# A change to a kernel

A Trainium2 kernel in Tile. Each change is traced through the code before it is run; then its result is given, and at the end why.

## The inputs

From the reference program:

~~~python
D_MODEL = 1024
BATCH = 1
SEQ = 256
DEPTH = 1
MLSTM_HEADS = 4
MLSTM_HEAD_DIM = 256
MLSTM_WIDTH = MLSTM_HEADS * MLSTM_HEAD_DIM
MLSTM_CONV = 4
MLSTM_CHUNK = 64
MOBA_HEADS = 8
MOBA_HEAD_DIM = 128
MOBA_WIDTH = MOBA_HEADS * MOBA_HEAD_DIM
MOBA_BLOCK = 256
MOBA_TOPK = 3
MOBA_Q_CHUNK = 32
NUM_BUCKETS = 32
REL_MAX_DISTANCE = 128
D_FF = 2816
FFN_CONV = 3
ALPHA = (2 * DEPTH) ** 0.25
BETA = (8 * DEPTH) ** -0.25
LN_EPS = 1e-5
SPLIT_SIZES = (MLSTM_WIDTH, MLSTM_WIDTH, MLSTM_WIDTH, MLSTM_WIDTH,
               MLSTM_HEADS, MLSTM_HEADS,
               MOBA_WIDTH, MOBA_WIDTH, MOBA_WIDTH,
               D_MODEL, D_MODEL)
N_IN = 4 * MLSTM_WIDTH + 2 * MLSTM_HEADS + 3 * MOBA_WIDTH + 2 * D_MODEL
MLSTM_V_START = 2 * MLSTM_WIDTH
MLSTM_F_START = 4 * MLSTM_WIDTH + MLSTM_HEADS
MOBA_V_START = 4 * MLSTM_WIDTH + 2 * MLSTM_HEADS + 2 * MOBA_WIDTH
kernel_name = "hybrid_mlstm_moba_convffn_deepnorm"
~~~

The reference program's inputs, by name, type and shape:

~~~text
x: float32 [1, 256, 1024]
w_in: float32 [1, 1024, 9224]
b_in: float32 [1, 9224]
conv_qk: float32 [1, 4, 2048]
mlstm_norm: float32 [1, 1024]
rel_bias: float32 [32, 8]
w_branch_a: float32 [1, 1024, 1024]
w_branch_b: float32 [1, 1024, 1024]
w_out: float32 [1, 1024, 1024]
ln1_g: float32 [1, 1024]
ln1_b: float32 [1, 1024]
w_up: float32 [1, 1024, 5632]
conv_ffn: float32 [1, 3, 5632]
w_down: float32 [1, 2816, 1024]
ln2_g: float32 [1, 1024]
ln2_b: float32 [1, 1024]
~~~

## The kernel

This version passes the check below. Parts that the changes do not touch are left out, as marked.

~~~python
import math
from contextlib import ExitStack
import numpy as np
import concourse.bass as bass
import concourse.tile as tile
from concourse import mybir
from concourse._compat import with_exitstack
F32 = mybir.dt.float32
F32R = mybir.dt.float32r
BF16 = mybir.dt.bfloat16
AF = mybir.ActivationFunctionType
ALU = mybir.AluOpType
PSUM = bass.MemoryType.PSUM
DRAM = bass.MemoryType.DRAM
P = 128
S = 256
D = 1024
KT = D // P
# ... lines 19 to 21 left out
NB = 32
# ... lines 23 to 25 left out
ATT_SCALE = 128.0 ** -0.5
NEG = -1.0e30
LTOE = 384
WCOLS = KT * 264 + 64
# ... lines 30 to 34 left out
def chunk_order():
# ... lines 36 to 45 left out
    assert sum(k == "up" for k, _ in order) == NF and sum(k == "dn" for k, _ in order) == NF // 2
# ... lines 47 to 55 left out
class Kernel:
    def __init__(self, ctx, tc, wst, wif, xt, x, vec, rows, bif, rel, ident, onehot, out):
        self.ctx, self.tc, self.nc = ctx, tc, tc.nc
        self.wst, self.wif_d, self.xt_d, self.x_d, self.vec_d = wst, wif, xt, x, vec
        self.rows_d, self.bif_d, self.rel_d = rows, bif, rel
        self.ident_d, self.onehot_d, self.out = ident, onehot, out
        self.order = chunk_order()
        self.raw, self.w, self.extra, self.summed = {}, {}, {}, {}
        self.evac, self.side_pe, self.side_elem, self.mixed = {}, {}, {}, {}
# ... lines 65 to 71 left out
    def split_into(self, wh, wl, raw):
        self.nc.scalar.copy(wh, raw)
        self.nc.vector.tensor_sub(wl, raw, wh.bitcast(F32))
    def split(self, s):
        for f in self.split_parts(s):
            f()
    def split_parts(self, s):
# ... lines 79 to 88 left out
        e, z, n, _ = odd(*self.order[s])
# ... lines 90 to 96 left out
            self.summed[self.order[s][1] - (NF // 2 - 3)] = s, raw
        return [lambda c=c: self.split_into(*c) for c in cuts]
    def row_sums(self, n):
        s, raw = self.summed[n]
        for k in range(2):
            self.nc.scalar.activation(self.st[0]["r"], raw[:, k * D:(k + 1) * D], AF.Copy,
                                      accum_out=self.sums[:, n, k, 0:1])
    def split_sums(self, n):
        s, _ = self.summed.pop(n)
        a = self.col(s, D)
        wh, wl = (bass.AP(t.tensor, t.offset + D, [list(t.ap[0]), [a, 2], [1, 2]]) for t in self.w[s])
        self.split_into(wh, wl, self.sums[:, n])
    def col(self, s, c):
        e, z, n, _ = odd(*self.order[s])
        return c + (e if c >= 256 else 0) + (z if c >= 2048 - n else 0)
    def mm3(self, ps, ah, al, bh, bl, start, stop, first=None, only=(0, 1, 2)):
        a = (ah if first is None else first, ah, al)
        b = (bh, bl, bh)
        for i in only:
            self.nc.tensor.matmul(ps, a[i], b[i], start=start and i == 0, stop=stop and i == 2)
    def mm_feat(self, s, ps, xh, xl, mid=None):
        wh, wl = self.w.pop(s)
        _, _, n, first = odd(*self.order[s])
        ks = list(range(KT))
        for i, j in enumerate((1, 0) if first and n == P else (0, 1)):
            if i and mid:
                mid()
            js = ks[-1:] + ks[:-1] if first and 256 - n <= j * P else ks
            for k in js:
                a = self.col(s, k * 256 + j * P)
                self.mm3(ps[:, j, :], wh[:, a:a + P], wl[:, a:a + P], xh[:, k, :], xl[:, k, :], k == js[0],
                         k == js[-1])
    def mm_tok(self, s, ps, xh, xl, toks=(0, 1), kouter=False, ks=range(KT), first=None, only=(0, 1, 2),
               ends=(0, KT - 1)):
        todo = [(k, t) for k in ks for t in toks] if kouter else [(k, t) for t in toks for k in ks]
        for k, t in todo:
            c = slice(t * P, (t + 1) * P)
            a = self.col(s, k * 256)
            wh, wl = (w[:, a:a + 256] for w in self.w[s])
            self.mm3(ps[t], xh[:, k, c], xl[:, k, c], wh, wl, k == ends[0], k == ends[1],
                     first if (k, t) == todo[0] else None, only)
    def ps_main(self, name):
        return self.psum.tile([P, 2, 256], F32, tag="mm", name=name, bufs=3)
    def ps_side(self, shape, name):
        return self.psum.tile(shape, F32, tag="sd", name=name, bufs=5)
    def run(self):
        tc, nc, ctx = self.tc, self.nc, self.ctx
        const = ctx.enter_context(tc.tile_pool(name="const", bufs=1))
        self.stream = ctx.enter_context(tc.tile_pool(name="stream", bufs=3))
        self.psum = ctx.enter_context(tc.tile_pool(name="psum", bufs=1, space=PSUM))
        dram = ctx.enter_context(tc.tile_pool(name="dram", bufs=1, space=DRAM))
        self.const = const
        ctx.enter_context(tc.manual_schedule())
        y_cm = tc.tile_pool(name="y", bufs=1, side="right")
        yp = y_cm.__enter__()
        mix_cm = tc.tile_pool(name="mix", bufs=1)
        mp = mix_cm.__enter__()
        self.yp, self.mp = yp, mp
        pre_cm = tc.tile_pool(name="pre", bufs=1)
        self.xp = xp = pre_cm.__enter__()
        warm = xp.tile([P, 512], BF16, name="warm")
        nc.vector.memset(warm, 0.0)
        wps = self.ps_side([P, 512], "warm_ps")
        for i in range(8):
            nc.tensor.matmul(wps, warm[:, :P], warm, start=True, stop=True)
        xraw = xp.tile([P, KT, S], F32, tag="xraw", name="xraw")
        xth = mp.tile([P, KT, S], F32R, name="xth")
        xtl = mp.tile([P, KT, S], F32R, name="xtl")
        self.xth, self.xtl = xth, xtl
        bo = xp.tile([P, D], F32, name="bo")
        self.bvm = mp.tile([P, D], F32, name="bvm")
# ... lines 168 to 175 stand in the diff
        self.sg = {"ga": sga, "gb": yp.tile([P, KT, S], F32, name="sgb")}
        yah, yal = (yp.tile([P, KT * S + 64], F32R, name=n) for n in ("yah", "yal"))
        self.yah, self.yal = (t[:, 0:KT * S].rearrange("p (k s) -> p k s", k=KT) for t in (yah, yal))
        self.ybh = yp.tile([P, KT, S], F32R, name="ybh")
        self.ybl = yp.tile([P, KT, S], F32R, name="ybl")
        self.sigo = sigo = mp.tile([P, 2, D], F32, name="sigo")
        self.ident, self.vec = ident, vec
        raw = [self.stream.tile([P, 2048], F32, tag="raw", name=f"raw{s}", bufs=3) for s in range(2)]
        raw += [self.sg["gb"].rearrange("p k s -> p (k s)"), sigo.rearrange("p k s -> p (k s)")]
        whl = [tuple(self.stream.tile([P, WCOLS], F32R, tag=n, name=f"{n}{s}", bufs=3) for n in ("wh", "wl"))
               for s in (0, 2, 3)]
        whl.insert(1, tuple(t[:, 24:24 + KT * S] for t in (yah, yal)))
        whl[2], whl[3] = (tuple(t[:, 48:48 + KT * 264] for t in whl[s]) for s in (2, 3))
        brow = sga[0:1, :, :].rearrange("p k s -> p (k s)")
        dma = nc.sync.dma_start
        cut = [(k // 4, slice(k % 4 * 512, k % 4 * 512 + 512)) for k in range(KT)]
        pieces = {0: 1, 1: 1, 2: 1, 3: 1, 4: 2, 6: 2}
        for k, (s, c) in enumerate(cut):
            dma(xraw[:, k], self.xt_d[:, k])
            for t in (2, 3, s) if k < 2 else (2, s, 3):
                if t == s:
                    dma(raw[s][:, c], self.wst[s, :, c])
                elif k in pieces:
                    d = slice(k * 256, (k + pieces[k]) * 256)
                    dma(raw[t][:, d], self.wst[t, :, d])
                if t == 3 and k == 0:
                    nc.gpsimd.dma_start(self.wif, self.wif_d)
            if k == 3:
                dma(brow.rearrange("p (a d) -> p a d", a=2), self.rows_d[0:2, :].unsqueeze(0))
# ... lines 205 to 215 stand in the diff
            if k == 0:
                nc.gpsimd.tensor_copy(self.xfirst, xth[:, 0, 0:P])
            n = pieces.get(k, 0)
            d = slice(k * 256, (k + n) * 256)
            if n:
                self.split_into(whl[2][0][:, d], whl[2][1][:, d], raw[2][:, d])
            if k >= 2:
                self.split_into(whl[s][0][:, c], whl[s][1][:, c], raw[s][:, c])
            if k == 0:
                self.split_into(v3[0][:, :, 256:264], v3[1][:, :, 256:264], self.wif)
            if n:
                self.split_into(*(t[:, k:k + n, 0:256] for t in v3),
# ... lines 228 to 246 stand in the diff
                   for n in ("qm", "km", "kb")}
        self.qb = [mp.tile([P, 2, P], d, name=f"qb{n}") for n, d in (("h", F32R), ("l", F32R), ("f", F32))]
        self.kbf = mp.tile([P, 2, P], F32, name="kbf")
        self.vb = [mp.tile([P, S], d, name=f"vb{n}") for n, d in (("h", F32R), ("l", F32R), ("f", F32))]
        self.vmh = mp.tile([P, 2, 258], F32R, name="vmh")
        self.vml = mp.tile([P, 2, 258], F32R, name="vml")
        for j in range(2):
            g.memset(self.vmh[:, j, 256:258].bitcast(F32), 1.0)
            g.memset(self.vml[:, j, 256:258].bitcast(F32), 0.0)
        self.cbuf = mp.tile([P, 2, S + 3], F32, name="cbuf")
        for j in range(2):
            g.memset(self.cbuf[:, j, 0:3], 0.0)
        self.nM = mp.tile([P, S], F32, name="nM")
        self.nMb = mp.tile([P, S], F32, name="nMb")
        self.toe = mp.tile([P, 2, S], F32, name="toe")
        self.cv = {n: mp.tile([P, 2, S], F32, name="cv" + n) for n in ("qm", "km")}
        self.ones4 = xp.tile([4, 2 * S], F32, name="ones4")
        g.memset(self.ones4[:, 0:S], 1.0)
        g.memset(self.ones4[:, S:2 * S], 0.0)
        self.mhalf = const.tile([P, 2], F32, name="mhalf")
        for j in range(2):
            g.memset(self.mhalf[:, j:j + 1], -0.5)
        N = len(self.order)
        self.start_g = {}
        for s, (kind, i) in enumerate(self.order):
# ... lines 272 to 290 stand in the diff
            if s == 10:
                pre_cm.__exit__(None, None, None)
                self.open_att(att_cm.__enter__())
            if s == first["wa"]:
                self.elem_work(s)
                att_cm.__exit__(None, None, None)
                mix_cm.__exit__(None, None, None)
                self.open_post(post_cm.__enter__())
                mg = mg_cm.__enter__()
                self.mgh = mg.tile([P, KT, S], F32R, name="mgh")
                self.mgl = mg.tile([P, KT, S], F32R, name="mgl")
            if s == first["wo"]:
                self.elem_work(s)
                y_cm.__exit__(None, None, None)
                zp = ahead_cm.__enter__()
                for j in range(2):
                    self.extra[first["up"] + j] = tuple(
                        zp.tile([P, 2112], F32R, name=f"ahead{n}{j}") for n in "hl")
            if s == first["up"]:
                self.elem_work(s)
                mg_cm.__exit__(None, None, None)
                self.fp = ffn_cm.__enter__()
                self.fp.tile([P, 24], F32, name="gap")
            late = s == first["up"]
            self.elem_work(s, [] if late else self.split_parts(s + 2))
            self.load(s + 5)
            if s in (first["wo"], first["wo"] + 1):
                self.split(s + 4)
            getattr(self, "step_" + kind)(s, i)
            for f in self.side_pe.pop(s, []):
                f()
            if late:
                self.split(s + 2)
        self.finish()
        ahead_cm.__exit__(None, None, None)
        ffn_cm.__exit__(None, None, None)
        post_cm.__exit__(None, None, None)
    def elem_work(self, s, split=()):
        work = self.evac.pop(s - 1, [])
        work = (list(work) if isinstance(work, (list, tuple)) else [work]) + self.side_elem.pop(s, [])
        work = self.mixed.pop(s, lambda w: w)(work)
        split = list(split)
        for f in work:
            if f is not None:
                f()
            elif split:
                split.pop(0)()
        for f in split:
            f()
    def open_att(self, ap):
        self.ap = ap
        self.pt = [(ap.tile([P, 2, P], F32R, name=f"pth{i}"), ap.tile([P, 2, P], F32R, name=f"ptl{i}"),
                    ap.tile([P, P], F32, name=f"ptf{i}")) for i in range(2)]
    def backward(self, t):
        return bass.AP(t.tensor, t.offset + S - 1, [list(t.ap[0]), [-1, S]])
    def load_band(self, g):
        t = self.table[2 * g:2 * g + 2, 1:S + 1].unsqueeze(0)
        rows = bass.AP(t.tensor, t.offset, [[1, P], *t.ap[1:]])
        self.nc.gpsimd.dma_start(self.toe, rows)
    def step_o(self, whl, bo):
        nc = self.nc
        mm = nc.tensor.matmul
        banks = [[self.ps_side([P, 512], f"ps_o0{t}") for t in "ab"]]
        banks += [[t.rearrange("p a b -> p (a b)")[:, 0:n] for t in (self.ps_main(f"ps_o{c}a"),
                                                                   self.ps_side([P, 2, 256], f"ps_o{c}b"))]
                  for c, n in ((2, 256), (3, 264))]
        self.psg = banks[2]
        def rows(k):
            a, b = (t[:, k % 4 * 512:k % 4 * 512 + 512] for t in whl[k // 4])
            for i, n in ((1, 256), (2, 264), (0, 0)) if k < 2 else ((1, 256), (0, 0), (2, 264)):
                yield (banks[i], *((t[:, k * n:k * n + n] for t in whl[i + 1]) if i else (a, b)))
        for k in range(KT):
            def go(ps, x, w, start, stop):
                for t in range(2):
                    mm(ps[t], x[:, k, t * P:(t + 1) * P], w, start=start and k == 0, stop=stop and k == KT - 1)
# ... lines 366 to 369 left out
        cols = [slice(0, 512), slice(512, 768), slice(768, D)]
        def add(i, t):
            c = cols[i]
            nc.vector.tensor_add(self.sigo[:, t, c], banks[i][t][:, 0:c.stop - c.start], bo[:, c])
        def sig(i):
            so = self.sigo[:, :, cols[i]]
            nc.scalar.activation(so, so, AF.Sigmoid)
        self.o_sums = [lambda i=i, t=t: add(i, t) for i in (2, 1) for t in range(2)]
        self.evac[3] = [lambda t=t: add(0, t) for t in range(2)] + [None, None]
        self.side_elem.setdefault(5, []).extend([lambda i=i: sig(i) for i in range(3)])
    def step_conv(self, s, n, g):
        nc = self.nc
        ps = self.ps_main(f"ps_{n}{g}")
# ... lines 383 to 386 left out
        vec = self.vec
        def tap(t, j):
            c = V_CQK + t * 16 + ct + j
            return vec[:, c:c + 1]
        def taps():
            for j in range(2):
                nc.scalar.activation(buf[:, j, 3:], ps[:, j, :], AF.Identity, bias=vec[:, vb + j:vb + j + 1])
            for j in range(2):
                nc.scalar.activation(cv[:, j, :], buf[:, j, 3:], AF.Copy, scale=tap(3, j))
            for t in (2, 1, 0):
                for j in range(2):
                    nc.vector.scalar_tensor_tensor(cv[:, j, :], buf[:, j, t:t + S], tap(t, j), cv[:, j, :],
                                                   op0=ALU.mult, op1=ALU.add)
        def act():
            for m in ("qm", "km"):
                nc.scalar.activation(self.cv[m], self.cv[m], AF.Silu)
            for m in ("qm", "km"):
                self.split_into(*self.hl[m], self.cv[m])
        self.evac[s] = [taps, None, None, act] if n == "km" else [taps]
    def step_qm(self, s, g, *a):
        self.step_conv(s, "qm", g)
    def step_km(self, s, g, *a):
        self.step_conv(s, "km", g)
    def step_qb(self, s, g, *a):
        ps = self.ps_main(f"ps_qb{g}")
        self.mm_feat(s, ps, self.xth, self.xtl)
        h, l, f = self.qb
        self.evac[s] = lambda: self.split_heads(ps, V_BQB + 2 * g, slice(P, S), h, l, f)
    def step_kb(self, s, g, *a):
        ps = self.ps_main(f"ps_kb{g}")
        self.mm_feat(s, ps, self.xth, self.xtl)
        h, l = self.hl["kb"]
        self.evac[s] = lambda: self.split_heads(ps, V_BKB + 2 * g, slice(0, S), h, l, self.kbf)
    def split_heads(self, ps, voff, part, h, l, f):
        nc = self.nc
        bias = [self.vec[:, voff + j:voff + j + 1] for j in range(2)]
        for j in range(2):
            nc.scalar.activation(h[:, j, :], ps[:, j, part], AF.Identity, bias=bias[j])
        for j in range(2):
            nc.scalar.activation(f[:, j, :], ps[:, j, 0:P], AF.Identity, bias=bias[j])
        for j in range(2):
            nc.vector.scalar_tensor_tensor(l[:, j, :], ps[:, j, part], bias[j], h[:, j, :].bitcast(F32),
                                           op0=ALU.add, op1=ALU.subtract)
    def step_vm(self, s, g, *a):
        nc = self.nc
        ps = self.ps_main(f"ps_vm{g}")
        self.mm_tok(s, [ps[:, 0, :], ps[:, 1, :]], self.xth, self.xtl, first=self.xfirst)
        tmp = self.mp.tile([P, 2, 256], F32, tag="vtmp", name=f"vtmp{g}")
        def add():
            row = self.bvm[:, g * 256:(g + 1) * 256].unsqueeze(1).to_broadcast([P, 2, 256])
            nc.vector.tensor_add(tmp, ps, row)
        def cut():
            self.split_into(self.vmh[:, :, 0:256], self.vml[:, :, 0:256], tmp)
        self.evac[s] = [add, cut]
    def step_vb(self, s, g, *a):
        nc = self.nc
        ps = self.ps_main(f"ps_vb{g}")
        self.mm_tok(s, [ps[:, 0, :], ps[:, 1, :]], self.xth, self.xtl, first=self.xfirst if g == NG - 1 else None)
        h, l, f = self.vb
        def evac():
            self.split_into(h, l, ps[:, 0, :])
            nc.scalar.copy(f, ps[:, 1, :])
        self.evac[s] = evac
    def step_gate(self, s, n, g, voff):
        nc = self.nc
        ps = self.ps_main(f"ps_{n}{g}")
        self.mm_feat(s, ps, self.xth, self.xtl)
        def evac():
            for j in range(2):
                b = self.vec[:, voff + 2 * g + j:voff + 2 * g + j + 1]
                nc.scalar.activation(self.sg[n][:, 2 * g + j, :], ps[:, j, :], AF.Identity, bias=b)
        self.evac[s] = evac
    def step_ga(self, s, g, *a):
# ... lines 460 to 540 stand in the diff
        st = {}
        b = self.start_g[g]
        def row_m():
            nc.sync.dma_start(self.nMb, self.mrows[g:g + 1, :].to_broadcast([P, S]))
        def pe_s():
            qh, ql = self.hl["qm"]
            kh, kl = self.hl["km"]
            pss = self.ps_side([P, 2, S], f"pss{g}")
            for k in range(2):
                self.mm3(pss[:, 1, :], kh[:, k, 0:P], kl[:, k, 0:P], qh[:, k, :], ql[:, k, :], k == 0, k == 1)
            for k in range(2):
                nc.tensor.matmul(pss[:, 0, P:], self.cv["km"][:, k, P:], self.cv["qm"][:, k, P:],
# ... lines 553 to 560 stand in the diff
            a.activation(wt[:, 1:3, :], psw, AF.Exp, bias=self.gcol[:, 0, g:g + 1])
            nc.gpsimd.affine_select(wt[:, 0:2, :], wt[:, 0:2, :], pattern=[[0, 2], [1, P]], base=0,
                                    channel_multiplier=-1, compare_op=ALU.is_ge, fill=0.0)
            st["wt"] = wt
        def el_s():
            sp = st["wt"]
            src = st["pss"].rearrange("p t c -> p (t c)")[:, P:]
            v.scalar_tensor_tensor(sp.rearrange("p t c -> p (t c)"), src, 1.0 / 16.0,
                                   sp.rearrange("p t c -> p (t c)"), op0=ALU.mult, op1=ALU.mult)
            sph = self.ap.tile([P, 3, P], F32R, tag="sph", name=f"sph{g}")
            spl = self.ap.tile([P, 3, P], F32R, tag="spl", name=f"spl{g}")
            a.copy(sph, sp)
            st["sp"] = (sph, spl)
            st["spf"] = sp
        def el_s2():
            sph, spl = st["sp"]
            v.tensor_sub(spl, st["spf"], sph.bitcast(F32))
        def pe_n():
            sph, spl = st["sp"]
            n0 = self.ps_side([P, 258], f"psn0_{g}")
            n1 = self.ps_side([P, 258], f"psn1_{g}")
            vh, vl = self.vmh, self.vml
            self.mm3(n0, sph[:, 1, :], spl[:, 1, :], vh[:, 0, :], vl[:, 0, :], True, True)
            self.mm3(n1, sph[:, 2, :], spl[:, 2, :], vh[:, 0, :], vl[:, 0, :], True, False)
            self.mm3(n1, sph[:, 0, :], spl[:, 0, :], vh[:, 1, :], vl[:, 1, :], False, True)
            st["n"] = (n0, n1)
        def el_n1():
            mv = self.ap.tile([P, 2, 2], F32, tag="mv", name=f"mv{g}")
            den = self.ap.tile([P, 2], F32, tag="den", name=f"den{g}")
            scl = self.ap.tile([P, 2], F32, tag="scl", name=f"scl{g}")
            yt = self.ap.tile([P, 2, S], F32, tag="yt", name=f"yt{g}")
            bs = self.ap.tile([P, 2, 6], F32, tag="bs", name=f"bs{g}")
            n = st["n"]
            T = range(2)
            for t in T:
                v.bn_stats(bs[:, t, :], n[t][:, 0:S])
            for t in T:
                v.tensor_scalar(den[:, t:t + 1], n[t][:, S:S + 1], -1.0, None, op0=ALU.mult)
            for t in T:
                v.scalar_tensor_tensor(den[:, t:t + 1], n[t][:, S:S + 1], self.floor[:, t, g:g + 1], den[:, t:t + 1],
                                       op0=ALU.max, op1=ALU.max)
            for t in T:
                v.bn_aggr(mv[:, t, :], bs[:, t, :])
            v.reciprocal(den, den)
            st["nn"] = mv, den, scl, yt
        def el_n1b():
            mv, den, scl, yt = st["nn"]
            n = st["n"]
            for t in range(2):
                v.scalar_tensor_tensor(yt[:, t, :], n[t][:, 0:S], mv[:, t, 0:1],
                                       self.sigo[:, t, g * S:(g + 1) * S], op0=ALU.subtract, op1=ALU.mult)
                if t == 0:
                    v.tensor_mul(scl, mv[:, :, 1], den)
            v.tensor_mul(scl, scl, den)
            v.tensor_scalar(scl, scl, EPS, None, op0=ALU.add)
            nc.gpsimd.tensor_tensor(scl, scl, self.mhalf, op=ALU.pow)
            st["yt"], st["scl"], st["den"] = yt, scl, den
        def el_n2():
            yt, scl = st["yt"], st["scl"]
            v.tensor_mul(scl, scl, st["den"])
            for t in range(2):
                a.activation(yt[:, t, :], yt[:, t, :], AF.Copy, scale=scl[:, t:t + 1])
        def pe_y():
            psy = self.ps_side([P, 2, S], f"psy{g}")
            for j in range(2):
                for t in range(2):
                    nc.tensor.transpose(psy[:, j, t * P:(t + 1) * P], st["yt"][:, t, j * P:(j + 1) * P], self.ident)
            st["psy"] = psy
        def el_y():
            for j in range(2):
                c = 2 * g + j
                gain = self.vec[:, V_NORM + c:V_NORM + c + 1]
                a.activation(self.yah[:, c, :], st["psy"][:, j, :], AF.Copy, scale=gain)
                v.scalar_tensor_tensor(self.yal[:, c, :], st["psy"][:, j, :], gain, self.yah[:, c, :].bitcast(F32),
                                       op0=ALU.mult, op1=ALU.subtract)
        def pe_l(i):
            qh, ql, qf = self.qb
            kh, kl = self.hl["kb"]
            ps = self.ps_side([P, 2, S], f"psl{g}_{i}")
# ... lines 640 to 648 left out
        def el_l(i):
# ... lines 650 to 654 left out
            toe = self.backward(self.toe[:, i, :])
            seg = ((lg[:, 0, :], ps[:, 0, 0:P], toe[:, P:2 * P]),
                   (lg[:, 1:3, :].rearrange("p t c -> p (t c)"), ps[:, 1, :], toe))
            for t, (o, p, tb) in enumerate(seg):
                v.tensor_tensor_reduce(out=o, in0=p, in1=tb, scale=ATT_SCALE, scalar=-3.0e38, op0=ALU.add, op1=ALU.max,
                                       accum_out=mx[:, t:t + 1])
            v.tensor_scalar(mx, mx, -1.0, None, op0=ALU.mult)
            st["p", i] = lg
            st["m", i] = seg, mx, sm
        def el_e(i):
            seg, mx, sm = st["m", i]
            for t, (o, p, tb) in enumerate(seg):
                a.activation(o, o, AF.Exp, bias=mx[:, t:t + 1], accum_out=sm[:, t:t + 1])
        def el_l2(i):
            seg, mx, sm = st["m", i]
            v.reciprocal(sm, sm)
            for t, (o, p, tb) in enumerate(seg):
                a.activation(o, o, AF.Copy, scale=sm[:, t:t + 1])
        def pe_t(i):
            ps = self.ps_side([P, 3, P], f"pst{g}_{i}")
            for k in range(3):
                nc.tensor.transpose(ps[:, k, :], st["p", i][:, k, :], self.ident)
            st["t", i] = ps
        def el_t(i):
# ... lines 679 to 681 left out
            a.copy(tf, ps[:, 2, :])
        def pe_o():
            ps = self.ps_side([P, 2, S], f"pso{g}")
# ... lines 685 to 694 left out
        def el_o():
            ps = st["o"]
            for i in range(2):
                h = 2 * g + i
                bias = self.vec[:, V_BVB + h:V_BVB + h + 1]
                a.activation(self.ybh[:, h, :], ps[:, i, :], AF.Identity, bias=bias)
                v.scalar_tensor_tensor(self.ybl[:, h, :], ps[:, i, :], bias, self.ybh[:, h, :].bitcast(F32),
                                       op0=ALU.add, op1=ALU.subtract)
        def at(where, k, f):
            where.setdefault(b + k, []).append(f)
        if g:
            at(self.side_elem, 1, lambda: self.load_band(g))
        o = int(g < NG - 1)
        at(self.side_elem, 3 + o, row_m)
        at(self.side_pe, 4 + o, pe_s)
        at(self.side_pe, 4 + o, lambda: pe_l(0))
        at(self.side_pe, 5 + o, lambda: pe_l(1))
        at(self.side_pe, 5 + o, pe_n)
        if o:
            self.mixed[b + 6] = lambda w: [el_w, lambda: el_l(0), w[0], lambda: el_e(0), el_s, lambda: el_l2(0),
                                           el_s2] + w[1:]
        else:
            self.mixed[b + 5] = lambda w: [w[0], el_w, lambda: el_l(0), w[1], lambda: el_e(0), el_s,
                                           lambda: el_l2(0), el_s2] + w[2:]
        if g == 0:
            at(self.side_elem, 6, lambda: self.floor_exp())
        at(self.side_pe, 6 + o, lambda: pe_t(0))
        at(self.side_pe, 6 + o, lambda: pe_t(1))
        self.mixed[b + 6 + o] = lambda w: [lambda: el_l(1), lambda: el_e(1), el_n1] + w + [lambda: el_l2(1), el_n1b]
        at(self.side_pe, 7 + o, pe_y)
        at(self.side_pe, 7 + o, pe_o)
        self.mixed[b + 7 + o] = lambda w: [lambda: el_t(0), el_n2, lambda: el_t(1)] + w
        at(self.side_elem, 8 + o, el_y)
        at(self.side_elem, 8 + o, el_o)
    def open_post(self, pp):
# ... lines 730 to 735 left out
        self.x1h = pp.tile([P, KT, S], F32R, name="x1h")
        self.x1l = pp.tile([P, KT, S], F32R, name="x1l")
    def load_ln_rows(self, i):
        self.lnrow = []
        for j in range(2):
            t = self.pp.tile([P, D], F32, tag=f"lnrow{j}", name=f"lnrow{i}{j}")
            self.nc.gpsimd.dma_start(t, self.rows_d[2 + 2 * i + j:3 + 2 * i + j, :].to_broadcast([P, D]))
            self.lnrow.append(t)
    def step_wa(self, s, c, *a):
        nc = self.nc
        ps = self.ps_main(f"ps_wa{c}")
# ... lines 747 to 752 left out
    def step_wb(self, s, c, *a):
        nc = self.nc
        ps = self.ps_main(f"ps_wb{c}")
        self.mm_feat(s, ps, self.ybh, self.ybl)
        def evac():
# ... lines 758 to 763 left out
            nc.scalar.copy(h, gb)
            nc.vector.tensor_sub(l, gb, h.bitcast(F32))
        self.evac[s] = evac
    def step_wo(self, s, c, *a):
        nc, v = self.nc, self.nc.vector
        if c == 0:
            self.st = [self.ln_tiles(f"1_{t}") for t in range(2)]
            a0 = [self.ps_side([P, 512], f"mix0{h}") for h in range(2)]
            a1 = [self.ps_side([P, 512], "mix10"), self.ps_side([P, 256], "mix11"), self.ps_side([P, 256], "mix12")]
            self.acc = [a0, a1]
            self.dst = [[a0[0][:, 0:256], a0[0][:, 256:512], a0[1][:, 0:256], a0[1][:, 256:512]],
                        [a1[0][:, 0:256], a1[0][:, 256:512], a1[1], a1[2]]]
        w0 = s - c
        def mm(t, cc, ks=range(KT)):
            self.mm_tok(w0 + cc, [self.dst[0][cc], self.dst[1][cc]], self.mgh, self.mgl, toks=(t,), ks=ks)
        def pre(t, cols, bank):
            self.ln_part(self.st[t], self.xtok[:, t, :], self.acc[t][bank], cols)
        if c == 0:
            self.mm_tok(s, [self.dst[0][0], self.dst[1][0]], self.mgh, self.mgl, kouter=True)
# ... lines 783 to 792 left out
        elif c == 2:
# ... lines 794 to 797 left out
            self.side_pe.setdefault(s, []).append(lambda: self.x1_transpose(0, 0))
            self.evac[s] = [lambda: self.x1_split(0, 0)]
        else:
# ... lines 801 to 805 left out
            mm(1, 3, range(5, KT))
# ... lines 807 to 818 left out
    def ln_part(self, st, res, acc, cols):
        v = self.nc.vector
        c = slice(*cols)
        v.scalar_tensor_tensor(st["r"][:, c], res[:, c], ALPHA, acc, op0=ALU.mult, op1=ALU.add)
# ... lines 823 to 829 left out
    def ln_apply(self, out, st, cols):
        self.ln_center(st, cols)
        self.ln_gain(out, st, cols)
    def ln_center(self, st, cols):
        v = self.nc.vector
        for c in cols:
            v.scalar_tensor_tensor(st["r"][:, c], st["r"][:, c], st["mv"][:, 0:1], self.lnrow[0][:, c],
                                   op0=ALU.subtract, op1=ALU.mult)
    def ln_gain(self, out, st, cols):
        v = self.nc.vector
        for c in cols:
            v.scalar_tensor_tensor(out[:, c], st["r"][:, c], st["rs"], self.lnrow[1][:, c],
                                   op0=ALU.mult, op1=ALU.add)
# ... lines 843 to 846 left out
    def x1_transpose(self, t, h):
        ps = self.ps_main(f"ps_t{t}{h}").rearrange("p a b -> p (a b)")
        for k in range(4):
            kk = 4 * h + k
            self.nc.tensor.transpose(ps[:, k * P:(k + 1) * P], self.x1[:, t, kk * P:(kk + 1) * P], self.ident)
# ... lines 852 to 857 left out
    def step_up(self, s, i, *a):
        if i == 0:
            self.hid = {}
            self.pt_up = [self.ps_side([P, 2, S], f"ps_up{j}") for j in range(2)]
        if i < 2:
            ks = list(range(i, KT)) + [0] * i
            for k in ks:
                if i == 0 and k == KT - 1:
# ... lines 866 to 870 left out
            if i == 0:
# ... lines 872 to 875 left out
                self.side_pe.setdefault(s, []).append(trans)
# ... lines 877 to 879 left out
            def copy():
                for j in range(2):
                    self.nc.scalar.copy(tu[:, j], self.pt_up[j])
            def back():
                for j in range(2):
                    ps = self.ps_side([P, 2, S], f"ps_upT{j}")
                    for f in range(2):
                        for t in range(2):
                            self.nc.tensor.transpose(ps[:, f, t * P:(t + 1) * P], tu[:, j, t, f * P:(f + 1) * P],
                                                     self.ident)
                    self.pt_up[j] = ps
            self.evac[s] = copy
# ... lines 892 to 894 left out
        ps = self.ps_main(f"ps_up{i}")
# ... lines 896 to 902 left out
    def up_evac(self, i, get_ps):
        v, act, pp = self.nc.vector, self.nc.scalar, self.fp
        st = {}
        def tap(t, j):
            c = V_CFF + t * 2 * NF + j * NF + i
            return self.vec[:, c:c + 1]
        def conv():
# ... lines 910 to 913 left out
            for t in (1, 0):
                o = 2 - t
                for j in range(2):
                    v.scalar_tensor_tensor(cu[:, j, o:], ps[:, j, :S - o], tap(t, j), cu[:, j, o:],
                                           op0=ALU.mult, op1=ALU.add)
# ... lines 919 to 934 left out
    def step_dn(self, s, d, *a):
        nc = self.nc
        if d == 0:
            self.st = [self.ln_tiles(f"2_{t}") for t in range(2)]
            a0 = [self.ps_side([P, 512], f"ffn0{h}") for h in range(2)]
            a1 = [self.ps_side([P, 512], f"ffn1{h}") for h in range(2)]
# ... lines 941 to 944 left out
            self.quarter = self.ps_side([P, 256], "ffn12")
        d0 = NF // 2 - 3
        def mm(dd, kk, t, ps, cols, fresh=0):
            b = self.col(self.order.index(("dn", dd)), kk * D)
            w = [x[:, b + cols[0]:b + cols[1]] for x in self.w[self.order.index(("dn", dd))]]
# ... lines 950 to 952 left out
        def part(t, q):
            ps, cols = self.acc[t][q]
            self.ln_part(self.st[t], self.x1[:, t, :], ps, cols)
        if d < d0:
            for kk in range(2):
                for t in range(2):
                    for ps, cols in self.acc[t]:
                        mm(d, kk, t, ps, cols)
            self.w.pop(s)
            if d == d0 - 1:
                r = self.st[1]["r"]
                def so_far(q):
                    ps, cols = self.acc[1][q]
                    c = slice(*cols)
                    nc.vector.scalar_tensor_tensor(r[:, c], self.x1[:, 1, c], ALPHA, ps, op0=ALU.mult, op1=ALU.add)
# ... lines 968 to 972 left out
        (p0, c0), (p1, c1) = self.acc[1]
# ... lines 974 to 980 left out
        else:
            if d == d0 + 1:
                for k in ks:
                    mm(*k, 1, p0, c0, 2 * d0)
                def add():
                    r = self.st[1]["r"][:, 0:512]
                    nc.vector.tensor_add(r, r, p0)
                self.evac[s] = [add]
            else:
                for k in ks:
                    mm(*k, 1, p1[:, 0:258], (768, D + 2), 2 * d0)
# ... lines 992 to 1000 left out
    def finish(self):
# ... lines 1002 to 1006 left out
        ps = self.acc[1][1][0]
        lo, mid, hi = slice(0, 512), slice(512, 768), slice(768, D)
        v.tensor_scalar(mean, ps[:, 256:257], total, 1.0 / D, op0=ALU.add, op1=ALU.mult)
        act.activation(junk, r[:, lo], AF.Square, bias=mean, scale=-1.0, accum_out=s0)
        v.scalar_tensor_tensor(r[:, hi], ps[:, 0:256], mean, r[:, hi], op0=ALU.subtract, op1=ALU.add)
        act.activation(junk[:, 0:256], r[:, hi], AF.Square, scale=1.0 / 32.0, accum_out=s1)
        v.scalar_tensor_tensor(c[:, lo], r[:, lo], mean, gain[:, lo], op0=ALU.subtract, op1=ALU.mult)
        g.tensor_scalar(s0, s0, 1.0 / D, EPS, op0=ALU.mult, op1=ALU.add)
        v.tensor_mul(c[:, hi], r[:, hi], gain[:, hi])
# ... lines 1016 to 1021 left out
        for q in (slice(0, 384), slice(384, 768), hi):
            v.scalar_tensor_tensor(c[:, q], c[:, q], rs, bias[:, q], op0=ALU.mult, op1=ALU.add)
# ... lines 1024 to 1039 left out
_INS = ["wst", "wif", "xt", "x", "vec", "rows", "bif", "rel", "ident", "onehot"]
def _buckets(n):
    half = NB // 2
    nf = np.maximum(n, half).astype(np.float32)
    large = half + (np.log(nf / np.float32(half)) / math.log(REL_MAX / half) * (NB - half)).astype(np.int32)
    return np.where(n < half, n, np.minimum(large, NB - 1))
def _layout(w_in, b_in, conv_qk, mlstm_norm, rel_bias, w_branch_a, w_branch_b, w_out, ln1_g, ln1_b, w_up, conv_ffn,
            w_down, ln2_g, ln2_b, x):
    def cols(w, off, n=256):
        return w[:, off:off + n].reshape(KT, P, n).transpose(1, 0, 2).reshape(P, KT * n)
# ... lines 1050 to 1052 left out
    wst = np.empty((len(order), P, 2048), np.float32)
    up = w_up.reshape(KT, P, 2, NF, P)
    for s, (kind, i) in enumerate(order):
# ... lines 1056 to 1061 left out
        elif kind in flat:
            wst[s] = cols(flat[kind], i * 256)
        else:
            wst[s] = cols(w_in, start[kind] + i * 256)
    def col(a):
        return a.reshape(-1, P).T
    vec = np.concatenate(
        [col(b_in[o:o + D]) for o in (O_QM, O_KM, O_QB, O_KB, O_VB, O_GA, O_GB)]
        + [col(conv_qk), col(mlstm_norm), col(ln1_g), col(ln1_b), col(conv_ffn)], axis=1)
    rows = np.stack([b_in[O_O:O_O + D], b_in[O_VM:O_VM + D], ln1_g, ln1_b, ln2_g, ln2_b])
    dist = 255 - np.arange(LTOE)
    onehot = ((np.arange(NB)[:, None] == _buckets(np.maximum(dist, 0))[None, :]) & (dist >= 0)[None, :])
    return {
        "wst": wst,
        "wif": cols(w_in, O_I, 8).reshape(P, KT, 8),
        "xt": x[0].T.reshape(KT, P, S).transpose(1, 0, 2),
        "x": x[0],
        "vec": vec,
        "rows": rows,
        "bif": b_in[O_I:O_I + 8].reshape(1, 8),
        "rel": rel_bias,
        "ident": np.eye(P, dtype=np.float32),
        "onehot": onehot.astype(np.float32),
    }
def kernel(**inputs):
    import concourse.bacc as _bacc
    from concourse.bass_utils import run_bass_kernel_spmd as _run
    inputs = {k: np.asarray(v) for k, v in inputs.items()}
# ... lines 1090 to 1093 left out
    for name in _INS:
        a = np.ascontiguousarray(lay[name])
        arrays[f"in_{name}_dram"] = a
        args.append(nc.dram_tensor(f"in_{name}_dram", a.shape, mybir.dt.from_np(a.dtype), kind="ExternalInput").ap())
    args.append(nc.dram_tensor("out_0_dram", (1, S, D), F32, kind="ExternalOutput").ap())
# ... lines 1099 to 1102 left out
~~~

## The check

Each version is built for the chip and then run in the instruction-level simulator with its race detector on. The run must end, and the outputs must be finite and agree with the reference within bounds. A version can fail by a data race, a semaphore race, a deadlock, NaN or inf, wrong values, a read of memory that it has not written, or a refusal by the build. The simulator fills memory that was never written with NaN and refuses most reads of bytes that still belong to an earlier tile. Tile gives a tile its slot at its first write; tiles of one tag take their slots in the order in which the code first writes them, while other ready work may be reordered; a deadlock over slots is found when the kernel is built. The race detector takes semaphore waits and drains, with what follows from them, as order. Queue order serves between TensorE's matmuls and transposes, except in the row-tile case below; on another engine it does not order a compute instruction's write after an earlier compute instruction's read, whatever the distance. It also counts as data races, when nothing orders them, two engines on one PSUM bank and 32-partition quadrant, reads included; two matmuls from different row tiles of one tiling mode into one bank and quadrant; and two Pool instructions in which different Q7 cores both read or both write the same 16 partitions, the cores being counted from each operand's start partition. A wait on an engine's compute instruction covers its earlier compute instructions. Most reads of SBUF or PSUM bytes last written under another tensor's name are refused, padding included.

## Change 1, to the kernel above

~~~diff
--- before.py
+++ after.py
@@ -168,8 +168,7 @@
         bif = xp.tile([P, 8], F32, name="bif")
         ident = const.tile([P, P], F32, name="ident")
         vec = const.tile([P, NV], F32, name="vec")
-        rel = xp.tile([2 * NB, 8], F32, name="rel")
-        onehot = xp.tile([2 * NB, S], F32, name="onehot")
+        rel = xp.tile([8, NB], F32, name="rel")
         self.wif = xp.tile([P, KT, 8], F32, name="wif")
         self.xfirst = mp.tile([P, P + 16], F32R, name="xfirst")[:, 16:]
         sga = yp.tile([P, KT, S], F32, name="sga")
@@ -205,11 +204,7 @@
                 dma(bif, self.bif_d.to_broadcast([P, 8]))
         nc.gpsimd.partition_broadcast(bo, brow[:, 0:D])
         nc.gpsimd.partition_broadcast(self.bvm, brow[:, D:2 * D])
-        twice = (2, NB)
-        small = [(vec, self.vec_d), (ident, self.ident_d)]
-        for t, d in ((rel, self.rel_d.unsqueeze(0).to_broadcast([*twice, 8])),
-                     (onehot, self.onehot_d[:, 0:S].unsqueeze(0).to_broadcast([*twice, S]))):
-            small.append((t, d))
+        small = [(vec, self.vec_d), (ident, self.ident_d), (rel, self.rel_d.rearrange("b h -> h b"))]
         v3 = [t.rearrange("p (k f) -> p k f", k=KT) for t in whl[3]]
         for k, (s, c) in enumerate(cut):
             self.split_into(xth[:, k], xtl[:, k], xraw[:, k])
@@ -228,19 +223,13 @@
                                 raw[3][:, d].rearrange("p (k f) -> p k f", k=n))
             if k < 2:
                 self.split_into(whl[s][0][:, c], whl[s][1][:, c], raw[s][:, c])
-        both = xp.tile([2 * NB, 8], F32R, name="relhl")
-        oneh = self.ybl.rearrange("p k s -> p (k s)")[0:2 * NB, 0:S]
-        def rel_split():
-            nc.scalar.copy(both, rel)
-            nc.scalar.copy(oneh, onehot)
-            nc.vector.tensor_sub(both[NB:], rel[NB:], both[NB:].bitcast(F32))
         self.step_o(whl, bo)
         for s in range(4, 9):
             if s == 7:
                 self.split(4)
             self.load(s)
             if s < 6:
-                for _ in range(2):
+                for _ in range(2 if s == 4 else 1):
                     dma(*small.pop(0))
         g = nc.gpsimd
         self.hl = {n: (mp.tile([P, 2, S], F32R, name=n + "h"), mp.tile([P, 2, S], F32R, name=n + "l"))
@@ -272,19 +261,20 @@
             if kind == "qm":
                 self.start_g[i] = s
         self.pst = {}
-        self.rel_bias_expand(both, oneh, rel_split)
+        self.table = dram.tile([8, LTOE], F32, name="table")
+        self.mrows = dram.tile([4, S], F32, name="mrows")
         self.gates_schedule(bif)
+        self.gate_sums()
+        self.rel_bias_expand(rel)
         for gi in range(NG):
             self.group_schedule(gi)
-        self.table = dram.tile([8, LTOE], F32, name="table")
-        self.mrows = dram.tile([4, S], F32, name="mrows")
         att_cm = tc.tile_pool(name="att", bufs=1)
         post_cm = tc.tile_pool(name="post", bufs=1)
         mg_cm = tc.tile_pool(name="merged", bufs=1)
         ffn_cm = tc.tile_pool(name="ffn", bufs=1)
         ahead_cm = tc.tile_pool(name="ahead", bufs=1, side="right")
         first = {k: self.order.index((k, 0)) for k in ("wa", "wo", "up")}
-        for f in [self.gate_sums] + self.o_sums:
+        for f in self.o_sums:
             f()
         self.split(5)
         for s, (kind, i) in list(enumerate(self.order))[4:]:
@@ -460,81 +450,76 @@
         self.step_gate(s, "ga", g, V_BGA)
     def step_gb(self, s, g, *a):
         self.step_gate(s, "gb", g, V_BGB)
-    def rel_bias_expand(self, rel, onehot, split):
-        nc = self.nc
-        st = {}
-        def pe():
-            st["ps"] = ps = self.ps_side([8, S], "ps_rel")
-            nc.tensor.matmul(ps, rel, onehot, start=True, stop=True)
-        def elem():
-            ev = self.xp.tile([8, LTOE], F32, name="ev")
-            nc.vector.tensor_scalar(ev[:, P:LTOE], self.backward(st["ps"]), 1.0 / ATT_SCALE, None, op0=ALU.mult)
-            nc.vector.memset(ev[:, 0:P], NEG)
-            nc.gpsimd.dma_start(self.table, ev)
-            self.load_band(0)
-        self.side_elem.setdefault(4, []).append(split)
-        self.mixed[4] = lambda w: w[-1:] + w[:-1]
-        self.side_pe.setdefault(4, []).append(pe)
-        self.side_elem.setdefault(5, []).append(elem)
+    def rel_bias_expand(self, rel):
+        g = self.nc.gpsimd
+        ev = self.xp.tile([8, LTOE], F32, name="ev")
+        g.memset(ev[:, 0:P], NEG)
+        bucket = _buckets(np.arange(S))
+        one = int(np.argmax(bucket[1:] == bucket[:-1]))
+        runs = [(0, one, 0)]
+        for b in range(one, NB):
+            d = np.flatnonzero(bucket == b)
+            runs.append((int(d[0]), int(d[-1]) + 1, b))
+        for lo, hi, b in runs:
+            src = rel[:, b:b + 1].to_broadcast([8, hi - lo]) if lo else rel[:, 0:hi]
+            g.tensor_scalar(ev[:, P + lo:P + hi], src, 1.0 / ATT_SCALE, None, op0=ALU.mult)
+        g.dma_start(self.table, ev)
+        self.load_band(0)
     def gates_schedule(self, bif):
         nc, mp = self.nc, self.xp
         st = {}
-        v = nc.vector
+        v, g = nc.vector, nc.gpsimd
         def e0():
-            gt = mp.tile([P, 2, 8], F32, name="gt")
+            big = mp.tile([P, KT, S], F32, tag="xraw", name="gates")
+            g.memset(big[:, 7, :], 0.0)
+            gt, gx = big[:, 7, 0:P], big[:, 7, P:2 * P]
+            g4 = gt.rearrange("p (t w c) -> p t w c", t=2, w=2)
             for t in range(2):
-                v.tensor_add(gt[:, t, :], self.psg[t][:, 256:264], bif)
-            st["gt"] = gt
-        def p0():
-            ps = self.ps_side([4, 2, S], "ps_gt")
-            for w in range(2):
-                for t in range(2):
-                    nc.tensor.transpose(ps[:, w, t * P:(t + 1) * P], st["gt"][:, t, 4 * w:4 * w + 4], self.ident)
-            st["ps"] = ps
+                v.tensor_add(g4[:, t, :, 0:4], self.psg[t][:, 256:264].rearrange("p (w c) -> p w c", w=2),
+                             bif.rearrange("p (w c) -> p w c", w=2))
+            v.transpose(gx, gt)
+            for j in range(4):
+                src = gx[32 * j:32 * j + 4, :].rearrange("p (t w c) -> p w t c", t=2, w=2)
+                dst = big[0:4, 0:4:3, :].rearrange("p w (t j c) -> p w t j c", t=2, j=4)[:, :, :, j, :]
+                g.tensor_copy(dst, src)
+            st["g"] = G, t1, F, fs, M, nFM = [big[0:4, k, :] for k in range(6)]
+            st["big"] = big
         def e1():
-            ps = st["ps"]
-            big = mp.tile([P, KT, S], F32, tag="xraw", name="gates")
-            fs, t1, F, G, M, nFM, nM = (big[0:4, k, :] for k in range(7))
-            v.tensor_copy(fs, ps[:, 1, :])
+            G, t1, F, fs, M, nFM = st["g"]
             v.scalar_tensor_tensor(t1, fs, -1.0, fs, op0=ALU.mult, op1=ALU.min)
-            st["g"] = fs, t1, F, G, M, nFM, nM
         def e1a():
             t1 = st["g"][1]
             nc.scalar.activation(t1, t1, AF.Exp)
             nc.scalar.activation(t1, t1, AF.Ln, bias=1.0)
         def e1b():
-            fs, t1, F, G, M, nFM, nM = st["g"]
+            G, t1, F, fs, M, nFM = st["g"]
             one = self.ones4[:, 0:S]
             v.scalar_tensor_tensor(fs, fs, 0.0, t1, op0=ALU.min, op1=ALU.subtract)
             v.tensor_tensor_scan(F, one, fs, 0.0, op0=ALU.mult, op1=ALU.add)
         def e1c():
-            fs, t1, F, G, M, nFM, nM = st["g"]
-            v.tensor_sub(G, st["ps"][:, 0, :], F)
+            G, t1, F, fs, M, nFM = st["g"]
+            v.tensor_sub(G, G, F)
             v.tensor_tensor_scan(M, self.ones4[:, S:2 * S], G, 0.0, op0=ALU.max, op1=ALU.max)
         def e1d():
-            fs, t1, F, G, M, nFM, nM = st["g"]
+            G, t1, F, fs, M, nFM = st["g"]
             v.tensor_scalar(self.nM[0:4, :], M, -1.0, None, op0=ALU.mult)
             v.scalar_tensor_tensor(nFM, F, -1.0, M, op0=ALU.mult, op1=ALU.subtract)
-            st.update(G=G, nFM=nFM)
             nc.sync.dma_start(self.mrows, self.nM[0:4, :])
-        def p1():
-            ps = self.ps_side([P, 2, 2, 4], "ps_gc")
-            for w, n in enumerate(("G", "nFM")):
-                for t in range(2):
-                    nc.tensor.transpose(ps[:, w, t, :], st[n][:, t * P:(t + 1) * P], self.ident[0:4, 0:4])
-            st["gc"] = ps
-        def e2():
-            self.gcol = self.const.tile([P, 2, 4], F32, name="gcol")
+        def e1e():
+            big = st["big"]
+            for w, k in enumerate((0, 5)):
+                v.transpose(big[0:32, 1 + w, :], big[0:32, k, :])
+            cols = self.const.tile([P, 2, 2, 4], F32, name="gcol")
+            for j in range(4):
+                src = big[0:32, 1:3, :].rearrange("p w (t j c) -> p w t j c", t=2, j=4)[:, :, :, j, 0:4]
+                g.tensor_copy(cols[32 * j:32 * j + 32], src)
+            self.gcol = cols[:, 0]
             self.floor = self.const.tile([P, 2, 4], F32, name="floor")
-            nc.scalar.copy(self.gcol, st["gc"][:, 0])
-            self.floor_exp = lambda: nc.scalar.activation(self.floor, st["gc"][:, 1], AF.Exp)
+            self.floor_exp = lambda: nc.scalar.activation(self.floor, cols[:, 1], AF.Exp)
         b = self.start_g[0]
         self.gate_sums = e0
-        self.side_pe.setdefault(b, []).append(p0)
         self.mixed[b + 1] = lambda w: w[0:1] + [e1, None, None] + w[1:] + [e1a]
-        self.mixed[b + 2] = lambda w: w + [e1b, None, e1c, None, e1d]
-        self.side_pe.setdefault(b + 5, []).append(p1)
-        self.gate_cols = e2
+        self.mixed[b + 2] = lambda w: w + [e1b, None, e1c, None, e1d, e1e]
     def group_schedule(self, g):
         nc = self.nc
         v, a = nc.vector, nc.scalar
@@ -553,8 +538,6 @@
                                  start=k == 0, stop=k == 1)
             st["pss"] = pss
         def el_w():
-            if g == 0:
-                self.gate_cols()
             wt = self.ap.tile([P, 3, P], F32, tag="wt", name=f"wt{g}")
             psw = self.nMb
             a.activation(wt[:, 0, :], psw[:, P:], AF.Exp, bias=self.gcol[:, 1, g:g + 1])
~~~

### Trace

1. Hunks in order.
- `rel` becomes [8, 32], loaded through `rearrange("b h -> h b")`; the `onehot` tile goes.
- `small` shrinks to 3 entries; `both`, `oneh`, `rel_split` go; pops are 2 at s=4 and 1 at s=5.
- `table` and `mrows` are declared earlier; `gate_sums()` and `rel_bias_expand(rel)` are called directly, before `o_sums`.
- `rel_bias_expand` runs on GpSimd with no PSUM tile `ps_rel`.
- `e0` allocates `big` (tag `xraw`), writes plane 7, uses `v.transpose` and GpSimd copies; `ps_gt` goes.
- `e1`, `e1c` read SBUF in place of PSUM; `e1e` replaces `p1`/`e2`, `ps_gc` goes; `cols` is [P,2,2,4].
- `el_w` loses `gate_cols()`.

2. The `small` list: 3 entries, pops 2+1 = 3. All three DMAs are traced in the `range(4, 9)` loop, ahead of `rel_bias_expand`. The counts agree.

3. The `rel` DMA: source `rel_d` [32, 8] read as [8, 32], last-dimension step 8 elements. The Trainium skill, "DMA: Bandwidth & Descriptors", says a strided last dimension lowers to one descriptor per element and advises against it. Here that is 256 descriptors, far under 65,535. The transposition is on the DRAM side, so the SBUF partition still comes from dim 0. Legal for the chip; whether the builder objects to an element-wise DMA is not shown by the printed lines and stays a risk.

4. Bucket runs. `_buckets` gives n for n<16. n=16 gives 16. With 128 as max distance, n=17 gives 16+int(ln(1.0625)/ln 8 · 16) = 16+int(0.47) = 16. So `one` = 16 and the first run (0,16,0) reads `rel[:, 0:16]` into `ev[:, 128:144]`. n=19 gives int(1.32)=1, n=21 gives 2, n=24 gives 3; each later bucket spans a ratio 8^(1/16) = 1.139, more than two integers, so `d` is never empty. Bucket 31 ends at 255, so `hi`=256 and `ev` ends at 384 = LTOE. With the memset of 0:128, all 384 columns are written before `g.dma_start(self.table, ev)`.

5. Does the table keep its meaning? Old: `ps[h, j]` = rel[bucket(255-j)], read backward, so `ev[128+d]` = rel[bucket(d)]/ATT_SCALE. New: `ev[128+d]` = `rel[h, bucket(d)]`/ATT_SCALE. Same values. `load_band(0)` reads `table` after its DMA write, a traced dependency, and `self.toe` is allocated before the call.

6. GpSimd neighbours on `ev`: every operand starts at partition 0 with 8 partitions, so core 0 handles each. No two cores meet there. All operands are SBUF.

7. Slot of tag `xraw` (pool `pre`, bufs=1): `big` is first written by `g.memset(big[:, 7, :], 0.0)`, which needs `xraw` released. Its readers are the `split_into(xth[:, k], xtl[:, k], xraw[:, k])` calls, all traced earlier and not dependent on later GpSimd work. In the old code `e0` also ran at this point. No cycle forms.

8. `e0` layout. `gt` column = t·64 + w·32 + c. The adds write c 0:4 from `psg[t][:, 256+4w+c]` on VectorE, one PSUM input. The other columns hold the zeros. `v.transpose(gx, gt)` works in 32×32 blocks (the Trainium skill, "VectorE: DVE Perf Modes"): `gx[32j+c, (t,w)·32+p]` = gate(w,c) of token t·128+32j+p. The copy sends `gx[32j:32j+4]` as (w,t,p) to planes 0 and 3 (`0:4:3`), column t·128 + j·32 + p. Plane 0 = G gets w=0 and plane 3 = `fs` gets w=1, matching old `ps[:, 0]` and `ps[:, 1]`. Shapes [4,2,2,32] on both sides.

9. Do those four GpSimd copies collide across cores? Counting from each operand's start partition, copy j has core 0 reading partitions 32j..32j+3 and core 0 writing partitions 0..3. Writes are all by one core. Reads fall in four different 16-partition groups. Against the memset: its core 2j wrote partitions 32j.. of plane 7, which copy j reads with core 0; but copy j waits on `v.transpose`, which overwrote `gx` and had to wait on the memset. Against other [P]-wide GpSimd instructions: core 0 reading partitions 32..35 (j=1) beside core 2 reading partitions 32..47 is counted as a race when both read the same 16 partitions unordered. Earlier GpSimd readers over 128 partitions include `tensor_copy(self.xfirst, xth[:, 0, 0:P])`. Copy j waits on the transpose, which waits on the memset, a later GpSimd instruction; a wait on an engine's compute instruction covers its earlier compute instructions. That closes it. The GpSimd work that follows, on `ev`, reads only partitions 0..7 with core 0.

10. `e1`..`e1d`: `t1` plane 1, `F` plane 2, `M` plane 4, `nFM` plane 5, each written on partitions 0:4 before being read. `v.tensor_sub(G, G, F)` is exact in place, both inputs in quadrant 0. Arithmetic unchanged.

11. `e1e`: which bytes does `v.transpose(big[0:32, 1 + w, :], big[0:32, k, :])` read? For w=0, k=0: partitions 0..31 of plane 0, 256 columns. For w=1, k=5: partitions 0..31 of plane 5. Writers under the name `gates`: the memset covers `big[:, 7, :]` only; the adds and first transpose stay in plane 7; the copies write `big[0:4, 0:4:3, :]`; `nFM` is `big[0:4, 5, :]`. So partitions 4..31 of planes 0 and 5 are never written by `gates`. They were last written by `dma(xraw[:, k], self.xt_d[:, k])` for k=0 and k=5, under the name `xraw`, in the shared slot. The copies after it use only columns 0:4 of each block, so the stale values would not reach `cols`, but the transpose still reads 28 stale partitions × 1 KiB. The check refuses most reads of bytes last written under another tensor's name, padding included. This happens on every schedule, at step b+2, in the first transpose of `e1e`.

12. Remainder of `e1e`: `src` [32,2,2,4] to `cols[32j:32j+32]`, token t·128+32j+p, matches old `gc[:, w, t, :]`. Copy j writes partitions 32j.. with cores 0 and 1; the four groups are disjoint. A later [P]-wide GpSimd write such as `affine_select` depends on `el_w`, which waits on `gcol`. Any GpSimd work placed between would be in left-out lines, and any conflict there comes after step 11.

13. Removed PSUM tiles `ps_rel`, `ps_gt`, `ps_gc` lower pressure on tag `sd` (5 slots). `self.mixed[4]` is dropped with `split`; `self.mixed[b+1]` is still set. `gcol` and `floor_exp` are bound in `e1e` at b+2, before `el_w` at b+6 and `floor_exp` at b+6. SBUF use in `pre` falls.

14. Weighing. Possible earlier: a build objection to the strided `rel` DMA or to the partition-shifting GpSimd copies, neither shown by the printed lines; a cross-core GpSimd race, closed in step 9. Certain: the read of `big[4:32, 0, :]` still holding `xraw` bytes. The forecast is a refused stale read at the first transpose of `e1e`.

Verdict before the run: it reads memory that it has not written, or goes out of bounds (chance of passing: 6 in 100).

### Result

The version read memory that it had not written, or went out of bounds.

~~~text
RuntimeError: Attempt to read data for sbuf tensor gates_417 (id: 63) accessed memory that's potentially conflicting with
  - xraw_88 (line 162, id: 7)
~~~

## Trying a fix

Step 11 already found this: the message's sbuf tensor gates_417 is `big`, and xraw_88 is the previous holder of its slot. The refused bytes are partitions 4 to 31 of planes 0 and 5, read by `e1e`. Both planes need a write under `gates` first.

~~~diff
--- before.py
+++ after.py
@@ -472,4 +472,5 @@
         def e0():
             big = mp.tile([P, KT, S], F32, tag="xraw", name="gates")
+            g.memset(big[0:32, 0:6:5, :], 0.0)
             g.memset(big[:, 7, :], 0.0)
             gt, gx = big[:, 7, 0:P], big[:, 7, P:2 * P]
~~~

Slice `0:6:5` names planes 0 and 5, so all 32 partitions that the two transposes read belong to `gates`. The gate copies and `nFM` overwrite rows 0 to 3 afterwards. The copies wait for a transpose that waits for the later memset, which covers the new one. No space is added, and cores 0 and 1 write their own partitions. The remaining risk is a Pool race or wrong value that the stop hid. Chance of passing: 80 in 100.

The patched version passed the check.

The run confirms that writing planes 0 and 5 on partitions 0 to 31 under `gates` removes the refusal, and that no race or wrong value stood behind it; the patched version was not run on a chip. The patch only quiets the check: by the code the values in `cols` are the same with and without it. It costs one more GpSimd write and gives up no part of the change. Whether plane 5 alone would have been refused was not tested.

## Why change 1 failed

The rule is the check's: most reads of bytes last written under another tensor's name are refused, even where the result is discarded. The earlier kernel shared the slot too, but read only `big[0:4, k, :]`, each plane written there first, so the other partitions never mattered.

By the code only the checker objects: the 32×32 block transpose sends partitions 4..31 to columns 4..31 of each block, and the copies into `cols` take only `0:4` (not run on a chip).

The trace in hindsight. Step 11 decided it, by comparing what is written under `gates` with what `e1e` reads.

Step 4 assumed 128 for `REL_MAX`, whose definition is left out; the reference's `REL_MAX_DISTANCE` is 128. Step 12 left any GpSimd work in left-out lines open. The patched version keeps the strided `rel` DMA and the partition-shifting GpSimd copies, so the build doubts of steps 3 and 14 are settled, and the race questions of steps 9 and 12 are settled for the simulator only.

To carry over. When an instruction reads more of a tile than the data it needs, as a VectorE 32×32 transpose of four rows does, check that all the bytes it reads were written under that tile's name, even those whose results are discarded. In a reused slot the unwritten bytes still belong to the earlier tile.
